# A change to a kernel

A Trainium2 kernel in raw Bass for eight cores. Each change is traced through the code before it is run; then its result is given, and at the end why.

## The inputs

From the reference program:

~~~python
D_MODEL = 1024
BATCH = 1
SEQ = 512
DEPTH = 2
N_HEADS = 16
D_NOPE = 64
D_V = 64
D_CQ = 256
D_CKV = 128
IDX_HEADS = 8
IDX_DIM = 64
TOPK_MAX = 256
Q_BLOCK = 128
W_IN_COLS = D_CQ + D_CKV + IDX_DIM + IDX_HEADS
CONV_WIDTH = 31
D_FF = 4 * D_MODEL
NUM_BUCKETS = 32
MAX_EXACT = 16
MAX_DISTANCE = 128
EPS = 1e-6
N_ATTN_LAYERS = (DEPTH + 1) // 2
N_CONV_LAYERS = DEPTH // 2
kernel_name = "dsa_conformer_interleaved_hybrid"
_drawn_inputs = setup_inputs
def setup_inputs(seed: int = 0) -> dict:
    key = jax.random.key(seed)
    ks = iter(jax.random.split(key, 32))
    nrm = lambda shape, scale: jax.random.normal(next(ks), shape, jnp.float32) * scale
    gain = lambda shape: 1.0 + 0.05 * jax.random.normal(next(ks), shape, jnp.float32)
    nA, nB, D = N_ATTN_LAYERS, N_CONV_LAYERS, D_MODEL
    return {
        "x": nrm((BATCH, SEQ, D), 1.0),
        "norm_mix": gain((DEPTH, D)),
        "norm_mlp": gain((DEPTH, D)),
        "norm_final": gain((D,)),
        "rel_bias": nrm((NUM_BUCKETS, N_HEADS), 0.5),
        "attn_w_in": nrm((nA, D, W_IN_COLS), D ** -0.5),
        "attn_q_norm": gain((nA, D_CQ)),
        "attn_kv_norm": gain((nA, D_CKV)),
        "attn_kidx_norm": gain((nA, IDX_DIM)),
        "attn_w_qidx": nrm((nA, D_CQ, IDX_HEADS * IDX_DIM), D_CQ ** -0.5),
        "attn_w_uq": nrm((nA, D_CQ, N_HEADS * D_NOPE), D_CQ ** -0.5),
        "attn_w_uk": nrm((nA, D_CKV, N_HEADS, D_NOPE), D_CKV ** -0.5),
        "attn_w_uv": nrm((nA, D_CKV, N_HEADS, D_V), D_CKV ** -0.5),
        "attn_w_o": nrm((nA, N_HEADS * D_V, D), (N_HEADS * D_V) ** -0.5),
        "conv_w_pw1": nrm((nB, D, 2 * D), D ** -0.5),
        "conv_b_pw1": nrm((nB, 2 * D), 0.02),
        "conv_w_dw": nrm((nB, CONV_WIDTH, D), CONV_WIDTH ** -0.5),
        "conv_b_dw": nrm((nB, D), 0.02),
        "conv_ln_g": gain((nB, D)),
        "conv_ln_b": nrm((nB, D), 0.02),
        "conv_w_pw2": nrm((nB, D, D), D ** -0.5),
        "conv_b_pw2": nrm((nB, D), 0.02),
        "mlp_w_up": nrm((DEPTH, D, D_FF), D ** -0.5),
        "mlp_w_down": nrm((DEPTH, D_FF, D), D_FF ** -0.5),
    }
def setup_inputs(seed=0):
    import zlib
    import numpy as np
    out = dict(_drawn_inputs(seed))
    spreads = {}
    factors = {'attn_kv_norm': 3.133,
     'conv_b_pw1': 6.557,
     'conv_b_dw': 3.889,
     'conv_ln_b': 7.811,
     'conv_b_pw2': 4.455,
     'conv_ln_g': 3.833}
    for name, (base, spread) in spreads.items():
        noise = np.random.default_rng([zlib.crc32(name.encode()), seed]).standard_normal(out[name].shape)
        drawn = base * np.exp(spread * noise) if base else spread * noise
        out[name] = __import__('jax').numpy.asarray(drawn.astype(out[name].dtype))
    for name, factor in factors.items():
        out[name] = (out[name] * factor).astype(out[name].dtype)
    return out
~~~

## The kernel

This version passes the check below. Parts that the changes do not touch are left out, as marked.

~~~python
from contextlib import ExitStack
import concourse.bass as bass
from concourse import mybir
from concourse.alu_op_type import AluOpType as ALU
F32 = mybir.dt.float32
ACT = mybir.ActivationFunctionType
AXIS = mybir.AxisListType
CORES = 8
P = 128
SEQ, D, D_FF = 512, 1024, 4096
KT = D // P
HEADS, D_HEAD = 16, 64
# ... lines 13 to 17 left out
NB, MAX_DISTANCE = 32, 128
TAPS = 31
EPS = 1e-6
MASKED, NOT_YET, TAKEN = -1e30, -3e38, -3.4e38
OWN = SEQ // CORES
HALO = 32
ROWS = OWN + HALO
# ... lines 25 to 32 left out
GROUPS = D_FF // FF
C_WO, C_MLP0 = 0, 4
C_PW1 = C_MLP0 + 8 * GROUPS
# ... lines 36 to 38 left out
RING, EARLY = 18, 10
def mlp_chunk(layer, kind, j):
    first = (C_MLP0, C_MLP1)[layer]
    if kind == "up":
        return first + (4 * j if j < 2 else 8 * j - 8)
# ... lines 44 to 64 stand in the diff
    with ctx:
        def sb(name, shape, dt=F32):
            return ctx.enter_context(nc.sbuf_tensor(name, shape, dt))
        def sem(name):
            return ctx.enter_context(nc.semaphore(name))
        ring = sb("ring", [P, RING, CHUNK])
        attn_b = sb("attn_b", [P, 4096])
        sa = sb("sa", [P, 4096])
        sc = sb("sc", [P, 5120])
        x = sb("x", [ROWS, D])
# ... lines 75 to 81 stand in the diff
        attn_a = ring[:, EARLY:RING, :].rearrange("p c n -> p (c n)")
        band = tiles(attn_a[0:ROWS, 0:HEADS * BAND], BAND)
        ckv = tiles(attn_a[:, 3584:4096], P)
        lg = tiles(attn_a[0:ROWS, 4096:4096 + HEADS * SEQ], SEQ)
        val = tiles(attn_a[:, 12288:16384], HEADS * D_HEAD)
# ... lines 87 to 92 left out
        cq, kid, kidT = sa[0:ROWS, 1344:1600], tiles(sa[:, 1600:2112], P), sa[:, 2112:2624]
        relu_s = tiles(sa[0:ROWS, 2624:3648], SEQ)
        score = sc[0:ROWS, 0:512]
        pT, oT, o = tiles(sc[:, 1536:2304], KB * ROWS), tiles(sc[:, 3840:4608], ROWS), tiles(sc[0:ROWS, 512:768], P)
        caus = sc[0:ROWS, 4608:5120]
# ... lines 98 to 115 stand in the diff
        y = sc[0:OWN, 3584:4608]
        v5, ms9, v10, r10 = small[:, 0:5], small[:, 5:14], small[:, 14:24], small[:, 24:34]
        sso = small[0:ROWS, 34:35]
        wsc = small[0:ROWS, 40:48]
        m8 = small[0:ROWS, 48:56]
# ... lines 121 to 127 stand in the diff
        (vec_in, own_in, xo_in, rel_in, caus_in, wq_in, wu_in, rev_out, band_in, bias_in, out_done, const_rdy,
         win_rdy, sqk_rdy, ssum_add, ss_mm, rev_mm, rev_rdy, kv_mm, own_mm, stat_rdy, own_stat, ckv_rdy,
# ... lines 130 to 138 stand in the diff
                "kv_mm", "own_mm", "stat_rdy", "own_stat", "ckv_rdy", "kid_rdy", "cq_rdy", "kT_mm", "kT_rdy",
                "cqT_mm", "cqT_rdy", "qi_mm", "qi_rdy", "qh_mm", "qh_rdy", "sc_mm", "sc_relu", "sc_acc", "taken",
# ... lines 141 to 150 stand in the diff
            return vec[:, v + k:v + k + 1]
        def at(c):
            return ring[:, c % RING, :]
        def chunk_wait(engine, c):
            engine.wait_ge(ring_in[c % RING], 16 * (c // RING + 1))
        def product_wait(engine, layer, kind, j):
# ... lines 157 to 168 stand in the diff
            elif c >= EARLY + 6:
                sp.wait_ge(pv_mm, HEADS)
            elif c >= EARLY + 2:
                sp.wait_ge(pt_mm, 4 * (c - EARLY - 1))
            elif c >= EARLY:
                sp.wait_ge(kT_mm, 2)
                sp.wait_ge(bias_added, HEADS)
        block = ctx.enter_context(nc.Block())
        @block.sync
        def _(sp):
            sp.dma_start(vec[:, :], vectors).then_inc(vec_in, 16)
            for i, (first, end) in enumerate(X_PARTS):
                sp.dma_start(xkT[:, first:end, :], keys_t[:, first:end, :]).then_inc(x_in[i], 16)
                sp.dma_start(win[:, first:end, :], w_in[:, first:end, :]).then_inc(x_in[i], 16)
                if i == 1:
                    sp.dma_start(xoT[:, :, :], own_t).then_inc(own_in, 16)
            sp.dma_start(x[:, :], own_x).then_inc(xo_in, 16)
            sp.dma_start(wqidx[:, :, :], w_qidx).then_inc(wq_in, 16)
            sp.dma_start(wuq[:, :, :], w_uq).then_inc(wu_in, 16)
            sp.dma_start(caus, causal).then_inc(caus_in, 16)
            sp.dma_start(wuk[:, :, :], w_uk).then_inc(wu_in, 16)
            sp.dma_start(wuv, w_uv).then_inc(wu_in, 16)
            sp.wait_ge(rev_rdy, 1)
            sp.dma_start(rev_dram.ap(), revs).then_inc(rev_out, 16)
            sp.wait_ge(rev_out, 16)
            skewed = bass.AP(tensor=rev_dram, offset=0, ap=[[1, ROWS], [REV, HEADS], [1, BAND]])
            sp.dma_start(band[:, :, :], skewed).then_inc(band_in, 16)
            for c in range(CHUNKS):
                slot_free(sp, c)
# ... lines 198 to 204 stand in the diff
            sp.dma_start(out, y).then_inc(out_done, 16)
            sp.wait_ge(out_done, 16)
        @block.gpsimd
        def _(pool):
            pool.memset(ident[:, :], 0.0).then_inc(const_rdy, 1)
            pool.memset(ones[:, :], 1.0).then_inc(const_rdy, 1)
            pool.wait_ge(const_rdy, 2)
            pool.affine_select(out=ident[:, :], in_=ident[:, :], compare_op=ALU.not_equal, fill=1.0, base=0,
                               pattern=[[-1, P]], channel_multiplier=1).then_inc(const_rdy, 1)
            for k in range(KT):
                pool.wait_ge(sqk_rdy, k + 1)
                if k == 0:
                    pool.tensor_scalar(ssum, sqk[:, 0, :], 1.0, 1.0, ALU.mult, ALU.mult).then_inc(ssum_add, 1)
                else:
                    pool.wait_ge(ssum_add, k)
                    pool.tensor_tensor(ssum, ssum, sqk[:, k % 2, :], ALU.add).then_inc(ssum_add, 1)
            pool.wait_ge(band_in, 16)
# ... lines 222 to 236 stand in the diff
            def square_root(dst, src):
                roots[0] += 1
                act.wait_ge(inv_rdy, roots[0])
                act.activation(dst, src, ACT.Sqrt).then_inc(root_rdy, 1)
            act.dma_start(relb, rel_bias).then_inc(rel_in, 16)
            act.dma_start(onehot, buckets).then_inc(rel_in, 16)
            def load_table(function):
                tables[0] += 1
                act.activation(small[:, 231:232], ones[:, 0:1], function).then_inc(table_rdy, 1)
                act.wait_ge(table_rdy, tables[0])
            tables = [0]
            act.wait_ge(const_rdy, 2)
            load_table(ACT.Sqrt)
            for k in range(KT):
# ... lines 251 to 253 left out
                act.activation(sqk[:, k % 2, :], xkT[:, k, :], ACT.Square, scale=D ** -0.5).then_inc(sqk_rdy, 1)
            act.wait_ge(xo_in, 16)
            act.activation(junk[0:ROWS, :], x[:, :], ACT.Square, scale=D ** -0.5, accum_out=sso).then_inc(own_stat, 1)
# ... lines 257 to 263 left out
            act.wait_ge(ones_rdy, 2)
# ... lines 265 to 268 left out
            for b in range(KB):
                act.activation(ckv[:, b, :], ps[:, b, 0:D_CKV], ACT.Copy, scale=r10[:, b:b + 1]).then_inc(ckv_rdy, 1)
            act.wait_ge(kT_mm, 1)
            act.activation(ckvT, ps[:, 6, :], ACT.Copy, scale=col(V_KVN)).then_inc(kT_rdy, 1)
            act.wait_ge(qi_mm, 1)
            act.activation(qiT.rearrange("p k n -> p (k n)"), ps[:, 4, 0:4 * ROWS], ACT.Copy).then_inc(qi_rdy, 1)
            def queries(n):
                act.wait_ge(qh_mm, n + 1)
                act.activation(qhT[:, 4 * n:4 * n + 4, :].rearrange("p k n -> p (k n)"), ps[:, 1 + n, 0:4 * ROWS], ACT.Copy,
                               scale=D_HEAD ** -0.5).then_inc(qh_rdy, 1)
# ... lines 279 to 303 left out
            for t in range(HEADS + 5):
# ... lines 305 to 309 left out
                if 0 <= h < HEADS:
# ... lines 311 to 313 left out
                    act.activation(pT[:, h % 2, :], ps[:, h % 2, 0:KB * ROWS], ACT.Copy).then_inc(pt_rdy, 1)
                if t % 2 == 0 and t >= 6:
                    pair = (t - 6) // 2
                    act.wait_ge(ot_mm, pair + 1)
                    act.activation(oT[:, pair, :], ps[:, 4 + pair % 2, 0:ROWS], ACT.Copy).then_inc(ot_rdy, 1)
            def norm_stat(n, rows):
                act.wait_ge(x_rdy, 2 * n + 2)
                act.activation(squares[0:rows, :] if n else junk[0:rows, :], x[0:rows, :], ACT.Square, scale=D ** -0.5,
                               accum_out=ms[n][0:rows, :]).then_inc(ss_rdy, 1)
            def mlp(layer):
# ... lines 324 to 343 left out
                take_hidden(0)
                for j in range(GROUPS):
                    if j + 2 < GROUPS:
                        take_rows(j + 2)
                    if j + 1 < GROUPS:
# ... lines 349 to 389 stand in the diff
                act.activation(dsq[:, t], dev[:, t], ACT.Square, scale=D ** -0.5).then_inc(dsq_rdy, 1)
            load_table(ACT.Sqrt)
            square_root(root, inv)
            load_table(ACT.Silu)
            for k in range(KT):
                t = slice(OWN * k, OWN * k + OWN)
                act.wait_ge(z_rdy, k // HALF + 1)
                act.activation(sz[:, t], z[:, t], ACT.Silu, scale=col(V_LNG, k), bias=col(V_LNB, k)).then_inc(silu_rdy, 1)
# ... lines 398 to 406 left out
            act.wait_ge(rr_rdy, 4)
            act.activation(y[:, 512:1024], y[:, 512:1024], ACT.Copy, scale=rr[3][0:OWN, :]).then_inc(y_rdy, 1)
        @block.vector
        def _(dve):
            links = [0]
            def link(ins):
                links[0] += 1
                ins.then_inc(chain, 1)
                dve.wait_ge(chain, links[0])
# ... lines 416 to 424 left out
            def row_inverse_root(dst, mean_square, rows):
                v = v10[0:rows, 0:1]
                link(dve.tensor_scalar(v, mean_square, EPS, None, ALU.add))
                return inverse_root(dst, v, inv10[0:rows, 0:1], root10[0:rows, 0:1], step10[0:rows, 0:1])
# ... lines 429 to 434 stand in the diff
                dve.tensor_scalar(win[:, k, :], win[:, k, :], col(V_MIX0, k), None, ALU.mult).then_inc(win_rdy, 1)
            dve.wait_ge(own_stat, 1)
            dve.wait_ge(ones_rdy, 3)
            dve.tensor_scalar(v10[0:ROWS, 9:10], sso, EPS, None, ALU.add)
# ... lines 439 to 450 left out
            for ins in own_scaled:
                ins.then_inc(cq_rdy, 1)
# ... lines 453 to 455 left out
            for n in range(2):
                dve.tensor_scalar(cqT[:, n, :], ps[:, 5, 128 * n:128 * n + ROWS], col(V_QN, n), None, ALU.mult).then_inc(
                    cqT_rdy, 1)
            for b in range(KB):
                dve.wait_ge(ckv_rdy, b + 1)
                dve.tensor_scalar(tiles(kid[:, b, :], IDX_DIM), ps[:, b, D_CKV:KV_COLS].unsqueeze(1).to_broadcast([P, 2, IDX_DIM]),
                                  r10[:, 4 + b:5 + b], None, ALU.mult).then_inc(kid_rdy, 1)
            dve.wait_ge(kT_mm, 2)
            dve.tensor_scalar(kidT, ps[:, 7, :], col(V_KIN), None, ALU.mult).then_inc(kT_rdy, 1)
# ... lines 465 to 482 left out
            for t in range(HEADS + 4):
# ... lines 484 to 489 left out
                if t % 2 == 1 and t >= 5:
                    pair = (t - 5) // 2
                    two = slice(2 * pair, 2 * pair + 2)
# ... lines 493 to 498 left out
                    dve.tensor_tensor(tiles(o[:, pair % 2, :], D_HEAD), tiles(ps[0:ROWS, 2 + pair % 2, 0:P], D_HEAD),
                                      rsum[:, two].unsqueeze(2).to_broadcast([ROWS, 2, D_HEAD]), ALU.mult).then_inc(o_rdy, 1)
            dve.wait_ge(halo_mm, 1)
# ... lines 502 to 504 left out
            dve.wait_ge(used, C_MLP0)
            for half in range(2):
                t = slice(512 * half, 512 * half + 512)
                dve.tensor_tensor(x[0:OWN, t], own_half(half), x[0:OWN, t], ALU.add).then_inc(x_rdy, 1)
            def scaled_tiles(n, dst, rows, gain):
                for half in range(2):
                    dve.wait_ge(xt_mm, 2 * n + half + 1)
                    four = slice(4 * half, 4 * half + 4)
                    dve.tensor_tensor(dst[:, four, :], tiles(ps[:, 2 + half, 0:4 * rows], rows),
                                      vec[:, gain + 4 * half:gain + 4 * half + 4].unsqueeze(2).to_broadcast([P, 4, rows]),
                                      ALU.mult).then_inc(xg_rdy, 1)
# ... lines 516 to 518 left out
            dve.reciprocal(rr[0], ms[0]).then_inc(rr_rdy, 1)
            dve.wait_ge(rr_rdy, 1)
            dve.wait_ge(halo_mm, 2)
# ... lines 522 to 526 left out
            for half in range(2):
                t = slice(512 * half, 512 * half + 512)
                dve.scalar_tensor_tensor(x[0:OWN, t], own_half(half), rr[0][0:OWN, :], x[0:OWN, t], ALU.mult,
                                         ALU.add).then_inc(x_rdy, 1)
# ... lines 531 to 609 stand in the diff
            link(dve.tensor_scalar(mean, ps[:, 4, 0:OWN], 1.0 / D, None, ALU.mult))
            for half in range(2):
                t = slice(HALF * OWN * half, HALF * OWN * (half + 1))
                dve.tensor_tensor(tiles(dev[:, t], OWN), tiles(conv[:, t], OWN), over(mean, HALF), ALU.subtract).then_inc(
# ... lines 614 to 618 left out
            for half in range(2):
                t = slice(HALF * OWN * half, HALF * OWN * (half + 1))
                zt = tiles(z[:, t], OWN)
                dve.tensor_tensor(zt, tiles(dev[:, t], OWN), over(rstd, HALF), ALU.mult).then_inc(z_rdy, 1)
            dve.wait_ge(bp2_add, 1)
            dve.wait_ge(used, C_MLP1)
            for half in range(2):
                t = slice(512 * half, 512 * half + 512)
                dve.tensor_tensor(x[0:OWN, t], own_half(half), x[0:OWN, t], ALU.add).then_inc(x_rdy, 1)
# ... lines 628 to 630 left out
            dve.reciprocal(rr[2][0:OWN, :], ms[2][0:OWN, :]).then_inc(rr_rdy, 1)
            dve.wait_ge(rr_rdy, 3)
            product_wait(dve, 1, "down", GROUPS - 1)
            for half in range(2):
                t = slice(512 * half, 512 * half + 512)
                dve.scalar_tensor_tensor(x[0:OWN, t], own_half(half), rr[2][0:OWN, :], x[0:OWN, t], ALU.mult,
                                         ALU.add).then_inc(x_rdy, 1)
            dve.wait_ge(nfin_in, 16)
# ... lines 639 to 649 left out
        def _(pe):
            def keep_clock(pause, bank):
                for _ in range(PAUSES[pause]):
                    pe.matmul(ps[:, bank, 0:P], ones[:, :], ones[:, :], start=True, stop=True)
# ... lines 654 to 747 left out
            def own_product(side, w, bank, first, last):
                n = w.shape[1] // 2
                for half in range(2):
                    mm = pe.matmul(ps[OWN * half:OWN * half + OWN, bank, 0:n], side, w[:, n * half:n * half + n],
                                   start=first, stop=last)
                return mm
            def halo_product(side, w, bank, first, last):
                n = w.shape[1] // 4
                for q in range(4):
                    mm = pe.matmul(ps[HALO * q:HALO * q + HALO, bank, 0:n], side, w[:, n * q:n * q + n], start=first, stop=last)
                return mm
            def out_product(pair):
# ... lines 760 to 762 left out
                w, first, last = tiles(at(c), D)[:, pair % 2, :], pair == 0, pair == KT - 1
# ... lines 764 to 802 left out
            def product(c, own, halo, own_bank, halo_bank, first, last):
                chunk_wait(pe, c)
                w = tiles(at(c), D)
                def own_rows():
                    own_product(own[0], w[:, 0, :], own_bank, first, False)
                    return own_product(own[1], w[:, 1, :], own_bank, False, last)
                def halo_rows():
                    halo_product(halo[0], w[:, 0, :], halo_bank, first, False)
                    return halo_product(halo[1], w[:, 1, :], halo_bank, False, last)
# ... lines 812 to 822 left out
            def mlp(layer):
                xs = x3g if layer else xg
                def up(j):
# ... lines 826 to 828 left out
                    for part in range(4):
                        if j == 0 and part % 2 == 0:
                            pe.wait_ge(xg_rdy, 4 * layer + part // 2 + 1)
                        two = [xs[:, 2 * part + i, :] for i in range(2)]
# ... lines 833 to 845 left out
                def own_side(j, f):
                    first = P * (f % 4) + OWN * (f // 4)
                    return hid_own[j % 2][:, first:first + OWN]
                def halo_side(j, f):
                    first = P * (f % 2) + HALO * (f // 2)
                    return hid_halo[j % 2][:, first:first + HALO]
                def down(j):
                    pe.wait_ge(hid_rdy, GROUPS * layer + j + 1)
                    for part in range(4):
                        two = range(2 * part, 2 * part + 2)
# ... lines 856 to 860 left out
                by_feature(0)
                for j in range(GROUPS):
                    if j + 2 < GROUPS:
                        up(j + 2)
# ... lines 865 to 921 stand in the diff
            for half in range(2):
                pe.wait_ge(dsq_rdy, half + 1)
                last = pe.matmul(ps[:, 5, 0:HALF * OWN], ones[:, :], dsq[:, HALF * OWN * half:HALF * OWN * (half + 1)],
                                 start=half == 0, stop=half == 1)
            last.then_inc(var_mm, 1)
            keep_clock("gated rows", 0)
            for part in range(4):
                pe.wait_ge(silu_rdy, 2 * part + 2)
# ... lines 930 to 934 left out
def kernel(**inputs):
# ... lines 936 to 954 left out
    weights = _np.stack(
# ... lines 956 to 958 left out
    def cols(v):
        return v.reshape(-1, P).T
    w_in = a["attn_w_in"][0]
    c_q, c_kv, k_idx, w_idx = _np.split(w_in, [D_CQ, D_CQ + D_CKV, D_CQ + D_CKV + IDX_DIM], axis=1)
# ... lines 963 to 969 stand in the diff
                    * (NB - near)).astype(_np.int32)
    bucket = _np.where(dist < near, dist, _np.minimum(large, NB - 1))
    buckets = (bucket[None, :] == _np.arange(NB)[:, None]).astype(_np.float32)
    buckets[NB - 1] -= 1.0
    shared = {
        "w_in": by_partition(_np.concatenate([c_kv, k_idx, c_q, w_idx], axis=1)),
        "rel_bias": _np.ascontiguousarray(a["rel_bias"]), "buckets": buckets,
# ... lines 977 to 983 stand in the diff
    maps = []
    for core in range(CORES):
        newest = OWN * core + OWN - 1
        keys = _np.zeros((SEQ, D), _np.float32)
# ... lines 988 to 990 left out
        visible = (slots[None, :] <= SEQ - 1 - rows[:, None]) & (token[None, :] >= 0)
        halo = _np.full((P, 1), 1.0 if core else 0.0, _np.float32)
        maps.append({"keys_t": by_partition(keys.T), "own_t": by_partition(own.T), "own_x": own,
                     "causal": _np.where(visible, 0.0, NOT_YET).astype(_np.float32),
# ... lines 995 to 1001 stand in the diff
    r = _run(nc, maps, core_ids=list(range(CORES)))
    return _np.concatenate([r.results[c]["out"][::-1] for c in range(CORES)])[None]
~~~

## The check

Each version is built for the chip and then run in the instruction-level simulator with its race detector on. The run must end, and the outputs must be finite and agree with the reference within bounds. A version can fail by a data race, a semaphore race, a deadlock, NaN or inf, wrong values, a read of memory that it has not written, or a refusal by the build. The simulator fills memory that was never written with NaN and refuses most reads of bytes that still belong to an earlier tile. The race detector takes semaphore waits and drains, with what follows from them, as order. Queue order serves between TensorE's matmuls and transposes, except in the row-tile case below; on another engine it does not order a compute instruction's write after an earlier compute instruction's read, whatever the distance. It also counts as data races, when nothing orders them, two engines on one PSUM bank and 32-partition quadrant, reads included; two matmuls from different row tiles of one tiling mode into one bank and quadrant; and two Pool instructions in which different Q7 cores both read or both write the same 16 partitions, the cores being counted from each operand's start partition. A wait on an engine's compute instruction covers its earlier compute instructions. Most reads of SBUF or PSUM bytes last written under another tensor's name are refused, padding included.

## Change 1, to the kernel above

~~~diff
--- before.py
+++ after.py
@@ -44,21 +44,15 @@
     return first + min(8 * j + 12, 8 * GROUPS - 4 * (GROUPS - j))
 V_MIX0, V_MLP0, V_MIX1, V_MLP1, V_QN, V_BDW, V_LNG, V_LNB, V_DW = 0, 8, 16, 24, 32, 34, 42, 50, 58
 V_KVN = V_DW + KT * TAPS
-V_KIN, V_HALO, V_ALL = V_KVN + 1, V_KVN + 2, V_KVN + 3
-BATCH = 4
-TAP_GROUPS, FIRST_SUMMED = 4, 2
-SCALAR_BATCHES = ((1, 3, 5, 7), (1, 3, 5, 7), (1, 3), (1, 3, 7))
-VECTOR_BATCHES = (((0,), (2,), (4,), (6,)), ((0,), (2,), (4,), (6,)), ((0, 2), (4, 6), (5, 7)), ((0, 2), (4, 5, 6)))
-SUM_ORDER = {2: ("v0", "s0", "v1", "s1", "v2"), 3: ("s0", "v0", "s1", "s2", "v1")}
-SCALAR_DONE = [sum(len(b) for b in SCALAR_BATCHES[:g]) for g in range(TAP_GROUPS)]
-VECTOR_DONE = {2: 0, 3: len(VECTOR_BATCHES[2])}
-def summed(g, name):
-    return (len(SUM_ORDER[2]) if g == 3 else 0) + SUM_ORDER[g].index(name) + 1
-TAP_STEPS = 11
+V_KIN, V_PW1 = V_KVN + 1, V_KVN + 2
+V_HALO, V_ALL = V_PW1 + 2 * KT, V_PW1 + 2 * KT + 1
+UNITS, BATCH, BATCHES, ACT_PLACES = 4, 2, 6, 16
+ACT_TAPS = BATCH * BATCHES
 HALF = KT // 2
 PAUSES = {"first inputs": 8, "projection norms": 9, "key latents": 4, "index queries": 6, "exponentials": 8,
-          "first probabilities": 3, "deviations": 5, "gated rows": 14, "second pointwise sums": 8}
-def program(nc, keys_t, own_t, own_x, causal, vectors, w_in, rel_bias, buckets, w_qidx, w_uq, w_uk, w_uv, b_pw1,
+          "first probabilities": 3, "deviations": 5, "gated rows": 14, "second pointwise sums": 8,
+          "attention's sums": 8, "first MLP's sums": 7}
+def program(nc, keys_t, own_t, own_x, causal, vectors, w_in, rel_bias, buckets, w_qidx, w_uq, w_uk, w_uv,
             b_pw2, norm_final, weights, out):
     rev_dram = nc.dram_tensor("reversed_bias", (HEADS, REV), F32, kind="Internal")
     ctx = ExitStack()
@@ -75,7 +69,7 @@
         vec = sb("vec", [P, V_ALL])
         ident = sb("ident", [P, P])
         ones = sb("ones", [P, P])
-        small = sb("small", [P, 240])
+        pick, small = sb("pick", [ROWS, P]), sb("small", [P, 240])
         ps = ctx.enter_context(nc.psum_tensor("ps", [P, 8, 512], F32))
         def tiles(ap, n):
             return ap.rearrange("p (k n) -> p k n", n=n)
@@ -98,18 +92,16 @@
         sqk, ssum = tiles(sc[:, 0:1024], SEQ), sc[:, 1024:1536]
         junk = sc[:, 2304:3328]
         relb, onehot, revs = sc[0:NB, 3328:3344], sc[0:NB, 3344:3344 + REV], sc[0:HEADS, 3840:3840 + REV]
-        bp1, bp2, nfin = tiles(sa[0:ROWS, 0:2048], 512), sa[0:OWN, 2048:3072], sa[0:OWN, 3072:4096]
+        bp2, nfin = sa[0:OWN, 2048:3072], sa[0:OWN, 3072:4096]
         relu_own, relu_halo = tiles(attn_b[:, 0:1024], 512), tiles(attn_b[:, 1024:1536], 256)
         hid_own = [attn_b[:, 1536 + 512 * b:2048 + 512 * b] for b in range(2)]
         hid_halo = [attn_b[:, 2560 + 256 * b:2816 + 256 * b] for b in range(2)]
         xg = tiles(sc[:, 1024:1792], ROWS)
-        h3T, ag, u = tiles(sc[:, 1792:2560], ROWS), tiles(sc[0:ROWS, 2560:3584], 512), tiles(sc[0:ROWS, 3584:4096], 256)
+        h3T = tiles(sc[:, 1792:2560], ROWS)
+        glu_own, glu_halo = tiles(sc[:, 2560:3072], 256), tiles(sc[:, 3072:3328], P)
+        gate = sc[:, 3328:3712].rearrange("p (b m n) -> p b m n", b=2, n=ROWS)
         uT, conv, dev, dsq = tiles(sc[:, 4096:4864], ROWS), sc[:, 0:512], sc[:, 512:1024], sc[:, 1024:1536]
-        act_taps, tap_sums, dve_taps = ([attn_b[:, 512 * i:512 * i + 512].rearrange("p (m j n) -> p m j n", m=2, n=OWN)
-                                         for i in r] for r in (range(4), range(4, 6), range(6, 8)))
-        extra_taps = sc[:, 1792:2304].rearrange("p (m j n) -> p m j n", m=2, n=OWN)
-        vec_taps = {2: (*tap_sums, dve_taps[0]), 3: (dve_taps[1], act_taps[3])}
-        further_taps = {2: dve_taps[1], 3: extra_taps}
+        act_taps = [attn_b[:, 256 * i:256 * i + 256].rearrange("p (m j n) -> p m j n", m=2, n=OWN) for i in range(ACT_PLACES)]
         z, sz, squares = sc[:, 2560:3072], sc[:, 3072:3584], sc[:, 2560:3584]
         x3g = tiles(sc[:, 1536:2048], OWN)
         last_squares = tiles(sc[0:OWN, 0:1024], 512)
@@ -121,7 +113,7 @@
         rmax, nmax, sums, rsum = (small[0:ROWS, 56 + 16 * i:72 + 16 * i] for i in range(4))
         ms, rr = [small[0:ROWS, 120 + i:121 + i] for i in range(4)], [small[0:ROWS, 124 + i:125 + i] for i in range(4)]
         ms3 = [small[0:OWN, 222 + i:223 + i] for i in range(2)]
-        mean = small[:, 128:192]
+        mean, rr2 = small[:, 128:192], small[:, 232:234]
         inv, root, step = (sc[:, 1536 + OWN * i:1536 + OWN * i + OWN] for i in range(3))
         inv10, root10, step10 = (small[:, 192 + 10 * i:202 + 10 * i] for i in range(3))
         variance, rstd = sc[:, 1728:1792], sc[:, 4608:4672]
@@ -130,9 +122,9 @@
          kid_rdy, cq_rdy, kT_mm, kT_rdy, cqT_mm, cqT_rdy, qi_mm, qi_rdy, qh_mm, qh_rdy, sc_mm, sc_relu, sc_acc, taken,
          mask_rdy, ql_mm, ql_rdy, lg_mm, lg_rdy, bias_added, lgd_rdy, nm_rdy, ex_rdy, rc_rdy, pt_mm, pt_rdy, pv_mm,
          o_rdy, ot_mm, ot_rdy, x_rdy, ss_rdy, rr_rdy, used, xt_mm, xg_rdy, relu_rdy, hid_rdy, ht_mm,
-         halo_mm, chain, ag_rdy, sig_rdy, u_rdy, ut_mm, ut_rdy, tap, mean_mm, dev_rdy, dsq_rdy,
+         halo_mm, chain, glu_mm, glu_own_rdy, glu_halo_rdy, gate_rdy, u_rdy, ut_mm, tap, mean_mm, dev_rdy, dsq_rdy,
          var_mm, z_rdy, silu_rdy, bp2_add, table_rdy, act_taps_rdy, conv_rdy, val_mm, val_rdy, inv_rdy, root_rdy,
-         ones_rdy, y_rdy, nfin_in, batch_summed, vec_taps_rdy) = (
+         ones_rdy, y_rdy, nfin_in, batch_summed, pick_rdy, pick_mm, rr2_rdy) = (
             sem(name) for name in (
                 "vec_in", "own_in", "xo_in", "rel_in", "caus_in", "wq_in", "wu_in", "rev_out", "band_in", "bias_in",
                 "out_done", "const_rdy", "win_rdy", "sqk_rdy", "ssum_add", "ss_mm", "rev_mm", "rev_rdy",
@@ -141,10 +133,10 @@
                 "mask_rdy", "ql_mm", "ql_rdy", "lg_mm", "lg_rdy", "bias_added", "lgd_rdy", "nm_rdy", "ex_rdy",
                 "rc_rdy", "pt_mm", "pt_rdy", "pv_mm", "o_rdy", "ot_mm", "ot_rdy", "x_rdy", "ss_rdy", "rr_rdy",
                 "used", "xt_mm", "xg_rdy", "relu_rdy", "hid_rdy", "ht_mm",
-                "halo_mm", "chain", "ag_rdy", "sig_rdy", "u_rdy", "ut_mm", "ut_rdy", "tap", "mean_mm",
+                "halo_mm", "chain", "glu_mm", "glu_own_rdy", "glu_halo_rdy", "gate_rdy", "u_rdy", "ut_mm", "tap", "mean_mm",
                 "dev_rdy", "dsq_rdy", "var_mm", "z_rdy", "silu_rdy", "bp2_add", "table_rdy", "act_taps_rdy",
                 "conv_rdy", "val_mm", "val_rdy", "inv_rdy", "root_rdy", "ones_rdy", "y_rdy", "nfin_in",
-                "batch_summed", "vec_taps_rdy"))
+                "batch_summed", "pick_rdy", "pick_mm", "rr2_rdy"))
         x_in = [sem(f"x_in{i}") for i in range(len(X_PARTS))]
         ring_in = [sem(f"ring_in{i}") for i in range(RING)]
         def col(v, k=0):
@@ -157,12 +149,11 @@
             engine.wait_ge(used, mlp_chunk(layer, kind, j) + 4)
         def own_half(half):
             return ps[OWN * half:OWN * half + OWN, 6, :]
-        def tap_added(g, number):
-            return TAP_STEPS * g + (3, 7, 9, 11)[number]
-        def batch_sums(g):
-            return ps[:, 4 + g, :].rearrange("p (m j n) -> p m j n", m=2, n=OWN)
-        def in_batch(b):
-            return min(BATCH, TAPS - BATCH * b)
+        def unit_sums(g):
+            return ps[:, 6 + g % 2, 0:256].rearrange("p (m j n) -> p m j n", m=2, n=OWN)
+        def values_and_gates(g):
+            return ps[:, 4 + g % 2, 0:4 * ROWS].rearrange("p (m s n) -> p m s n", m=2, n=ROWS)
+        U_STEPS = 3
         def slot_free(sp, c):
             if c >= RING:
                 sp.wait_ge(used, c - RING + 1)
@@ -198,7 +189,6 @@
                 sp.dma_start(at(c), weights[c]).then_inc(ring_in[c % RING], 16)
                 if c == C_MLP0 + 12:
                     sp.wait_ge(x_rdy, 2)
-                    sp.dma_start(bp1.rearrange("p k n -> p (k n)"), b_pw1.to_broadcast([ROWS, 2 * D])).then_inc(bias_in, 16)
                     sp.dma_start(bp2, b_pw2.to_broadcast([OWN, D])).then_inc(bias_in, 16)
                     sp.dma_start(nfin, norm_final.to_broadcast([OWN, D])).then_inc(nfin_in, 16)
             sp.wait_ge(y_rdy, 2)
@@ -222,15 +212,10 @@
             for h in range(HEADS):
                 pool.wait_ge(lg_rdy, h + 1)
                 pool.tensor_tensor(lg[:, h, NEAR:SEQ], lg[:, h, NEAR:SEQ], band[:, h, :], ALU.add).then_inc(bias_added, 1)
-            pool.wait_ge(bias_in, 32)
+            pool.wait_ge(bias_in, 16)
             pool.wait_ge(xt_mm, 4)
             pool.wait_ge(ss_rdy, 2)
             pool.tensor_tensor(x[0:OWN, :], x[0:OWN, :], bp2, ALU.add).then_inc(bp2_add, 1)
-            for g in range(4):
-                pool.wait_ge(sig_rdy, g + 1)
-                if g >= 2:
-                    pool.wait_ge(ut_mm, g - 1)
-                pool.tensor_tensor(u[:, g % 2, :], ag[:, g % 2, 0:256], ag[:, g % 2, 256:512], ALU.mult).then_inc(u_rdy, 1)
         @block.scalar
         def _(act):
             roots = [0]
@@ -349,41 +334,43 @@
                         take_hidden(j + 1)
             norm_stat(0, ROWS)
             mlp(0)
+            load_table(ACT.Sqrt)
             norm_stat(1, ROWS)
             square_root(root10[0:ROWS, 0:1], inv10[0:ROWS, 0:1])
-            def gate(g):
-                act.wait_ge(ag_rdy, g + 1)
-                act.activation(ag[:, g % 2, 256:512], ag[:, g % 2, 256:512], ACT.Sigmoid).then_inc(sig_rdy, 1)
+            load_table(ACT.Sigmoid)
+            def scale_rows(g):
+                act.wait_ge(used, C_PW1 + 2 * g + 2)
+                act.wait_ge(rr2_rdy, 1)
+                if g >= 2:
+                    act.wait_ge(ut_mm, g - 1)
+                act.activation(glu_own[:, g % 2, :], ps[:, g % 2, 0:256], ACT.Copy, scale=rr2[:, 0:1]).then_inc(glu_own_rdy, 1)
+            def gates(g):
+                act.wait_ge(ut_mm, g + 1)
+                if g >= 2:
+                    act.wait_ge(u_rdy, U_STEPS * (g - 1))
+                for m in range(2):
+                    act.activation(gate[:, g % 2, m, :], values_and_gates(g)[:, m, 1, :], ACT.Sigmoid,
+                                   bias=col(V_PW1 + KT, 2 * g + m)).then_inc(gate_rdy, 1)
             def multiply_taps(g, number):
-                b = SCALAR_BATCHES[g][number]
-                if g > FIRST_SUMMED:
-                    if number < len(SCALAR_BATCHES[g - 1]):
-                        act.wait_ge(batch_summed, summed(g - 1, f"s{number}"))
-                elif g:
-                    act.wait_ge(tap, tap_added(g - 1, number))
+                batch = BATCHES * g + number
+                if batch >= ACT_PLACES:
+                    act.wait_ge(batch_summed, batch - ACT_PLACES + 1)
                 for m in range(2):
-                    for i in range(BATCH * b, BATCH * b + in_batch(b)):
-                        w = col(V_DW, TAPS * (2 * g + m) + i)
-                        first = number == i - BATCH * b == 0
-                        last = act.activation(act_taps[number][:, m, i - BATCH * b, :], uT[:, 2 * g + m, i:i + OWN],
-                                              ACT.Identity, scale=w, bias=col(V_BDW, 2 * g + m) if first else 0.0)
+                    for j in range(BATCH):
+                        i = BATCH * number + j
+                        last = act.activation(act_taps[batch % ACT_PLACES][:, m, j, :], uT[:, 2 * g + m, i:i + OWN], ACT.Identity,
+                                              scale=col(V_DW, TAPS * (2 * g + m) + i), bias=0.0 if i else col(V_BDW, 2 * g + m))
                 last.then_inc(act_taps_rdy, 1)
-            gate(0)
-            def take_gated(g):
-                act.wait_ge(ut_mm, g + 1)
-                half = tiles(ps[:, 2 + g % 2, 0:2 * ROWS], ROWS)
-                two = slice(2 * g, 2 * g + 2)
-                act.activation(uT[:, two, 0:OWN], half[:, :, 0:OWN], ACT.Copy).then_inc(ut_rdy, 1)
-                act.activation(uT[:, two, OWN:ROWS], half[:, :, OWN:ROWS], ACT.Copy, scale=col(V_HALO)).then_inc(ut_rdy, 1)
-            take_gated(0)
-            for g in range(4):
-                act.wait_ge(ut_rdy, 2 * g + 2)
-                for number in range(len(SCALAR_BATCHES[g])):
+            scale_rows(0)
+            gates(0)
+            for g in range(UNITS):
+                act.wait_ge(u_rdy, U_STEPS * (g + 1))
+                for number in range(BATCHES):
                     multiply_taps(g, number)
-                    if number == min(2, len(SCALAR_BATCHES[g]) - 1) and g < TAP_GROUPS - 1:
-                        gate(g + 1)
-                if g < TAP_GROUPS - 1:
-                    take_gated(g + 1)
+                    if number == BATCHES - 2 and g < UNITS - 1:
+                        scale_rows(g + 1)
+                if g < UNITS - 1:
+                    gates(g + 1)
             for half in range(2):
                 t = slice(HALF * OWN * half, HALF * OWN * (half + 1))
                 act.wait_ge(dev_rdy, half + 1)
@@ -429,6 +416,11 @@
             dve.memset(v10[:, 9:10], 1.0).then_inc(ones_rdy, 1)
             dve.memset(ms9[:, 8:9], 1.0).then_inc(ones_rdy, 1)
             dve.memset(v5[:, 4:5], 1.0).then_inc(ones_rdy, 1)
+            dve.wait_ge(const_rdy, 3)
+            dve.tensor_copy(tiles(pick[0:OWN, :], OWN), ident[0:OWN, 0:OWN].unsqueeze(1).to_broadcast([OWN, 2, OWN])).then_inc(
+                pick_rdy, 1)
+            dve.tensor_copy(tiles(pick[OWN:ROWS, :], HALO),
+                            ident[OWN:ROWS, OWN:ROWS].unsqueeze(1).to_broadcast([HALO, 4, HALO])).then_inc(pick_rdy, 1)
             dve.wait_ge(vec_in, 16)
             for k in range(KT):
                 dve.wait_ge(x_in[X_PART[k]], 32)
@@ -531,79 +523,57 @@
             scaled_tiles(1, h3T, ROWS, V_MIX1)
             dve.wait_ge(ss_rdy, 2)
             row_inverse_root(rr[1], ms[1], ROWS).then_inc(rr_rdy, 1)
-            dve.wait_ge(rr_rdy, 2)
-            dve.wait_ge(bias_in, 32)
-            def gates(g):
-                dve.wait_ge(used, C_PW1 + 2 * g + 2)
+            dve.wait_ge(pick_mm, 1)
+            dve.tensor_copy(rr2, ps[:, 7, 0:2]).then_inc(rr2_rdy, 1)
+            dve.wait_ge(rr2_rdy, 1)
+            def scale_halo(g):
+                dve.wait_ge(glu_mm, g + 1)
                 if g >= 2:
-                    dve.wait_ge(u_rdy, g - 1)
-                dve.scalar_tensor_tensor(ag[:, g % 2, :], ps[0:ROWS, g % 2, :], rr[1], bp1[:, g, :], ALU.mult,
-                                         ALU.add).then_inc(ag_rdy, 1)
-            def windows(g, b):
-                n = in_batch(b)
-                w = uT[:, 2 * g:2 * g + 2, BATCH * b:BATCH * b + OWN]
-                weights_of = tiles(vec[:, V_DW + 2 * g * TAPS:V_DW + (2 * g + 2) * TAPS], TAPS)[:, :, BATCH * b:BATCH * b + n]
-                return (bass.AP(tensor=w.tensor, offset=w.offset, ap=[w.ap[0], w.ap[1], [1, n], w.ap[2]]),
-                        weights_of.unsqueeze(3).to_broadcast([P, 2, n, OWN]))
-            def convolve(g):
-                sums, first = tap_sums[g % 2], TAP_STEPS * g
-                def multiply(number, dst):
-                    dve.tensor_tensor(dst, *windows(g, VECTOR_BATCHES[g][number][0]), ALU.mult).then_inc(tap, 1)
-                def add(products, after):
-                    dve.wait_ge(tap, first + after)
-                    n = products.shape[2]
-                    dve.tensor_tensor(sums[:, :, 0:n, :], sums[:, :, 0:n, :], products, ALU.add).then_inc(tap, 1)
-                def add_scalar_taps(number, after):
-                    dve.wait_ge(act_taps_rdy, SCALAR_DONE[g] + number + 1)
-                    add(act_taps[number][:, :, 0:in_batch(SCALAR_BATCHES[g][number]), :], after)
-                dve.wait_ge(ut_rdy, 2 * g + 2)
-                multiply(0, sums)
-                multiply(1, dve_taps[0])
-                add_scalar_taps(0, 1)
-                multiply(2, dve_taps[1])
-                add(dve_taps[0], 3)
-                dve.wait_ge(tap, first + 5)
-                multiply(3, dve_taps[0])
-                add_scalar_taps(1, 5)
-                gates(g + 1)
-                add(dve_taps[1], 7)
-                add_scalar_taps(2, 8)
-                add(dve_taps[0], 9)
-                add_scalar_taps(3, 10)
-                dve.wait_ge(tap, first + TAP_STEPS)
-                dve.tensor_reduce(tiles(conv, OWN)[:, 2 * g:2 * g + 2, :], sums.rearrange("p m j n -> p m n j"), AXIS.X,
-                                  ALU.add).then_inc(conv_rdy, 1)
-            def take_sums(g):
-                dve.wait_ge(batch_summed, summed(g, SUM_ORDER[g][-1]))
-                dve.tensor_reduce(tiles(conv, OWN)[:, 2 * g:2 * g + 2, :], batch_sums(g).rearrange("p m j n -> p m n j"), AXIS.X,
-                                  ALU.add).then_inc(conv_rdy, 1)
-            def multiply_for_sums(g):
-                dve.wait_ge(ut_rdy, 2 * g + 2)
-                for number, batches in enumerate(VECTOR_BATCHES[g]):
-                    dst, further = vec_taps[g][number], further_taps[g]
-                    if g == 3 and number == 0:
-                        dve.wait_ge(vec_taps_rdy, VECTOR_DONE[3])
-                    if number:
-                        dve.wait_ge(vec_taps_rdy, VECTOR_DONE[g] + number)
-                    last = dve.tensor_tensor(dst, *windows(g, batches[0]), ALU.mult)
-                    for b in batches[1:]:
-                        n = in_batch(b)
-                        link(dve.tensor_tensor(further[:, :, 0:n, :], *windows(g, b), ALU.mult))
-                        last = dve.tensor_tensor(dst[:, :, 0:n, :], dst[:, :, 0:n, :], further[:, :, 0:n, :], ALU.add)
-                        if b != batches[-1]:
-                            link(last)
-                    last.then_inc(vec_taps_rdy, 1)
-                    if g == FIRST_SUMMED and number == 0:
-                        gates(g + 1)
-                    if g > FIRST_SUMMED and number == 0:
-                        take_sums(FIRST_SUMMED)
-            gates(0)
-            for g in range(FIRST_SUMMED):
-                convolve(g)
-            dve.wait_ge(conv_rdy, FIRST_SUMMED)
-            for g in range(FIRST_SUMMED, TAP_GROUPS):
-                multiply_for_sums(g)
-            take_sums(TAP_GROUPS - 1)
+                    dve.wait_ge(ut_mm, g - 1)
+                dve.tensor_scalar(glu_halo[:, g % 2, :], ps[:, 2 + g % 2, 0:P], rr2[:, 1:2], None, ALU.mult).then_inc(
+                    glu_halo_rdy, 1)
+            def gate_values(g):
+                for m in range(2):
+                    dve.wait_ge(gate_rdy, 2 * g + m + 1)
+                    dve.scalar_tensor_tensor(uT[:, 2 * g + m, :], values_and_gates(g)[:, m, 0, :], col(V_PW1, 2 * g + m),
+                                             gate[:, g % 2, m, :], ALU.add, ALU.mult).then_inc(u_rdy, 1)
+                dve.wait_ge(u_rdy, U_STEPS * g + 2)
+                rows = uT[:, 2 * g:2 * g + 2, OWN:ROWS]
+                dve.tensor_scalar(rows, rows, col(V_HALO), None, ALU.mult).then_inc(u_rdy, 1)
+            taps_added = [0]
+            def add_taps(g, taps):
+                for i in taps:
+                    for m in range(2):
+                        t = 2 * g + m
+                        total, window = conv[:, OWN * t:OWN * t + OWN], uT[:, t, i:i + OWN]
+                        if i == ACT_TAPS:
+                            ins = dve.tensor_scalar(total, window, col(V_DW, TAPS * t + i), None, ALU.mult)
+                        else:
+                            dve.wait_ge(tap, taps_added[0] - 1)
+                            ins = dve.scalar_tensor_tensor(total, window, col(V_DW, TAPS * t + i), total, ALU.mult, ALU.add)
+                        ins.then_inc(tap, 1)
+                        taps_added[0] += 1
+            def add_unit_sums(g):
+                dve.wait_ge(batch_summed, BATCHES * (g + 1))
+                dve.wait_ge(tap, 2 * (TAPS - ACT_TAPS) * (g + 1))
+                total = tiles(conv[:, 2 * OWN * g:2 * OWN * g + 2 * OWN], OWN)
+                link(dve.tensor_tensor(total, total, unit_sums(g)[:, :, 0, :], ALU.add))
+                dve.tensor_tensor(total, total, unit_sums(g)[:, :, 1, :], ALU.add).then_inc(conv_rdy, 1)
+            scale_halo(0)
+            gate_values(0)
+            early = ACT_TAPS + 10
+            for g in range(UNITS):
+                dve.wait_ge(u_rdy, U_STEPS * (g + 1))
+                add_taps(g, range(ACT_TAPS, early))
+                if g >= 2:
+                    add_unit_sums(g - 2)
+                if g < UNITS - 1:
+                    scale_halo(g + 1)
+                add_taps(g, range(early, TAPS))
+                if g < UNITS - 1:
+                    gate_values(g + 1)
+            add_unit_sums(UNITS - 2)
+            add_unit_sums(UNITS - 1)
             def over(t, n):
                 return t.unsqueeze(1).to_broadcast([P, n, OWN])
             dve.wait_ge(mean_mm, 1)
@@ -865,57 +835,79 @@
                     if j + 1 < GROUPS:
                         by_feature(j + 1)
                     down(j)
+            keep_clock("attention's sums", 0)
             transposed_rows(0, ROWS)
             mlp(0)
+            keep_clock("first MLP's sums", 0)
             transposed_rows(1, ROWS)
-            def gated_tiles(g):
-                pe.wait_ge(u_rdy, g + 1)
+            def first_pointwise(g):
+                def own_rows(part):
+                    for t in range(4):
+                        k = 4 * part + t
+                        last = own_product(h3T[:, k, 0:OWN], tiles(at(C_PW1 + 2 * g + part), 512)[:, t, :], g % 2, k == 0, k == KT - 1)
+                        if g and k == 1:
+                            by_channel(g - 1)
+                    return last
+                def halo_rows(part):
+                    for t in range(4):
+                        k = 4 * part + t
+                        last = halo_product(h3T[:, k, OWN:ROWS], tiles(at(C_PW1 + 2 * g + part), 512)[:, t, :], 2 + g % 2, k == 0,
+                                            k == KT - 1)
+                    return last
                 if g >= 2:
-                    pe.wait_ge(ut_rdy, 2 * g - 2)
-                for t in range(2):
-                    last = pe.transpose(ps[:, 2 + g % 2, ROWS * t:ROWS * t + ROWS], u[:, g % 2, P * t:P * t + P],
-                                        ident[0:ROWS, 0:ROWS])
+                    pe.wait_ge(glu_own_rdy, g - 1)
+                    pe.wait_ge(glu_halo_rdy, g - 1)
+                if g == 0:
+                    pe.wait_ge(xg_rdy, 3)
+                chunk_wait(pe, C_PW1 + 2 * g)
+                own_rows(0)
+                halo_rows(0).then_inc(used, 1)
+                if g == 0:
+                    pe.wait_ge(xg_rdy, 4)
+                chunk_wait(pe, C_PW1 + 2 * g + 1)
+                halo_rows(1).then_inc(glu_mm, 1)
+                if g == 0:
+                    pe.wait_ge(pick_rdy, 2)
+                    pe.wait_ge(rr_rdy, 2)
+                    pe.matmul(ps[:, 7, 0:1], pick[0:OWN, :], rr[1][0:OWN, :], start=True, stop=True)
+                    pe.matmul(ps[:, 7, 1:2], pick[OWN:ROWS, :], rr[1][OWN:ROWS, :], start=True, stop=True).then_inc(pick_mm, 1)
+                own_rows(1).then_inc(used, 1)
+            def by_channel(g):
+                pe.wait_ge(glu_own_rdy, g + 1)
+                pe.wait_ge(glu_halo_rdy, g + 1)
+                if g >= 2:
+                    pe.wait_ge(u_rdy, U_STEPS * (g - 1))
+                dst = values_and_gates(g)
+                for m in range(2):
+                    pe.transpose(dst[:, m, :, 0:OWN], glu_own[:, g % 2, P * m:P * m + P], tiles(ident[:, :], OWN))
+                last = pe.transpose(dst[:, :, :, OWN:ROWS].rearrange("p m s n -> p s m n"), glu_halo[:, g % 2, :],
+                                    ident.rearrange("p (s m n) -> p s m n", s=2, m=2))
                 last.then_inc(ut_mm, 1)
+            def sum_taps(g, numbers):
+                for number in numbers:
+                    batch = BATCHES * g + number
+                    pe.wait_ge(act_taps_rdy, batch + 1)
+                    if g >= 2 and number == 0:
+                        pe.wait_ge(conv_rdy, g - 1)
+                    pe.matmul(unit_sums(g), ident[:, :], act_taps[batch % ACT_PLACES], start=number == 0,
+                              stop=number == BATCHES - 1).then_inc(batch_summed, 1)
             def mean_sums(g):
                 pe.wait_ge(conv_rdy, g + 1)
                 for m in range(2 * g, 2 * g + 2):
                     last = pe.matmul(ps[:, 4, 0:OWN], ones[:, :], conv[:, OWN * m:OWN * m + OWN], start=m == 0,
                                      stop=m == KT - 1)
                 return last
-            for g in range(4):
-                if g >= 2:
-                    pe.wait_ge(ag_rdy, g - 1)
-                for part in range(2):
-                    c = C_PW1 + 2 * g + part
-                    if g == 0:
-                        pe.wait_ge(xg_rdy, 3 + part)
-                    chunk_wait(pe, c)
-                    for t in range(4):
-                        k = 4 * part + t
-                        if k == 2 and g:
-                            gated_tiles(g - 1)
-                        last = pe.matmul(ps[0:ROWS, g % 2, :], h3T[:, k, :], at(c)[:, 512 * t:512 * t + 512],
-                                         start=k == 0, stop=k == KT - 1)
-                    last.then_inc(used, 1)
-            def sum_batch(g, name):
-                number = int(name[1])
-                if name[0] == "s":
-                    pe.wait_ge(act_taps_rdy, SCALAR_DONE[g] + number + 1)
-                    batch, taps = act_taps[number], in_batch(SCALAR_BATCHES[g][number])
-                else:
-                    pe.wait_ge(vec_taps_rdy, VECTOR_DONE[g] + number + 1)
-                    batch, taps = vec_taps[g][number], in_batch(VECTOR_BATCHES[g][number][0])
-                first, last = (summed(g, SUM_ORDER[g][i]) for i in (0, -1))
-                pe.matmul(batch_sums(g)[:, :, 0:taps, :], ident[:, :], batch[:, :, 0:taps, :], start=summed(g, name) == first,
-                          stop=summed(g, name) == last).then_inc(batch_summed, 1)
-            for n, name in enumerate(SUM_ORDER[2]):
-                sum_batch(2, name)
-                if n == 1:
-                    gated_tiles(3)
+            for g in range(3):
+                first_pointwise(g)
+            sum_taps(0, range(BATCHES))
+            first_pointwise(3)
+            sum_taps(1, range(2))
+            by_channel(3)
+            sum_taps(1, range(2, BATCHES))
+            sum_taps(2, range(BATCHES))
             mean_sums(0)
             mean_sums(1)
-            for name in SUM_ORDER[3]:
-                sum_batch(3, name)
+            sum_taps(3, range(BATCHES))
             mean_sums(2)
             mean_sums(3).then_inc(mean_mm, 1)
             keep_clock("deviations", 0)
@@ -963,7 +955,7 @@
     vectors = [cols(a["norm_mix"][0]), cols(a["norm_mlp"][0]), cols(a["norm_mix"][1]), cols(a["norm_mlp"][1]),
                cols(a["attn_q_norm"][0]), cols(a["conv_b_dw"][0]), cols(a["conv_ln_g"][0]), cols(a["conv_ln_b"][0]),
                a["conv_w_dw"][0][::-1].T.reshape(KT, P, TAPS).transpose(1, 0, 2).reshape(P, KT * TAPS),
-               cols(a["attn_kv_norm"][0]), _np.concatenate([a["attn_kidx_norm"][0]] * 2)[:, None]]
+               cols(a["attn_kv_norm"][0]), _np.concatenate([a["attn_kidx_norm"][0]] * 2)[:, None], cols(a["conv_b_pw1"][0])]
     dist = _np.maximum(ROWS - 1 + MAX_DISTANCE - _np.arange(REV), 0)
     near = NB // 2
     large = near + (_np.log(_np.maximum(dist, 1).astype(_np.float32) / near) / _np.float32(_math.log(MAX_DISTANCE / near))
@@ -977,7 +969,6 @@
         "w_qidx": by_partition(a["attn_w_qidx"][0]), "w_uq": by_partition(a["attn_w_uq"][0]),
         "w_uk": by_partition(a["attn_w_uk"][0].transpose(1, 2, 0).reshape(HEADS * D_HEAD, D_CKV)),
         "w_uv": _np.ascontiguousarray(a["attn_w_uv"][0].reshape(D_CKV, HEADS * D_HEAD)),
-        "b_pw1": _np.ascontiguousarray(a["conv_b_pw1"][0].reshape(2, 4, 256).transpose(1, 0, 2)).reshape(1, 2 * D),
         "b_pw2": _np.ascontiguousarray(a["conv_b_pw2"]), "norm_final": a["norm_final"].reshape(1, D), "weights": weights}
     xs = a["x"][0]
     rows, slots = _np.arange(ROWS), _np.arange(SEQ)
@@ -995,7 +986,7 @@
                      "vectors": _np.ascontiguousarray(_np.concatenate(vectors + [halo], axis=1)), **shared})
     nc = _bacc.Bacc("TRN2", target_bir_lowering=False, num_devices=1)
     names = ("keys_t", "own_t", "own_x", "causal", "vectors", "w_in", "rel_bias", "buckets", "w_qidx", "w_uq",
-             "w_uk", "w_uv", "b_pw1", "b_pw2", "norm_final", "weights")
+             "w_uk", "w_uv", "b_pw2", "norm_final", "weights")
     args = [nc.dram_tensor(n, maps[0][n].shape, _mybir.dt.float32, kind="ExternalInput").ap() for n in names]
     args.append(nc.dram_tensor("out", (OWN, D), _mybir.dt.float32, kind="ExternalOutput").ap())
     program(nc, *args)
~~~

### Trace

**Step 1. The diff in order, no judgement.**
- Constants: `V_PW1` is added, `V_HALO`/`V_ALL` move, `UNITS, BATCH, BATCHES, ACT_PLACES = 4, 2, 6, 16`, and there are two new pauses. `b_pw1` leaves the arguments.
- SBUF: new `pick` [96, 128], `rr2 = small[:, 232:234]`. In `sc`, `glu_own` 2560:3072, `glu_halo` 3072:3328, `gate` 3328:3712. In `attn_b`, sixteen `act_taps` places.
- Semaphores: `glu_mm`, `glu_own_rdy`, `glu_halo_rdy`, `gate_rdy`, `pick_*`, `rr2_rdy` replace `ag_rdy`, `sig_rdy`, `ut_rdy`, `vec_taps_rdy`.
- PSUM views: `unit_sums` in banks 6/7, `values_and_gates` in banks 4/5.
- SP: the `bp1` load goes. Pool: `bias_in` 16, gating removed.
- ACT: `scale_rows`, `gates`, new `multiply_taps`.
- DVE: `pick` copies, `rr2`, `scale_halo`, `gate_values`, `add_taps`, `add_unit_sums`.
- PE: two `keep_clock` calls, `first_pointwise` (banks 0/1 own, 2/3 halo, 7 for `pick`), `by_channel`, `sum_taps`.
- Host: `cols(conv_b_pw1)` is appended.

**Step 2. Space and vector columns.** `V_DW` = 58, so `V_KVN` = 306, `V_KIN` = 307, `V_PW1` = 308, `V_HALO` = 324, `V_ALL` = 325. The host appends 16 columns after `V_KIN`, then `halo`, which matches. Taking CHUNK as 2048 (two `D` rows per chunk), bytes per partition are 147456 + 16384 + 16384 + 20480 + 4096 + 1300 + 3·512 + 960 = 208596. The SBUF page of the Trainium skill puts about 208 KiB, 212992, as usable. It fits.

**Step 3. `pick` and `rr2`.** `pick[0:OWN]` holds the 64-identity twice and `pick[OWN:ROWS]` the 32-identity four times. DVE waits `const_rdy` 3, which covers `affine_select`. PE waits `pick_rdy` 2 and `rr_rdy` 2. The result is `rr2[64s+n, 0] = rr[1][n]` and `rr2[32q+n, 1] = rr[1][64+n]`, as wanted. The second matmul's `start=True` clears bits in bank 7, not the data of column 0.

Do the two matmuls collide as row tiles? One has K = 64 at partition 0, the other K = 32 at partition 64. Those are row tiles of different sizes, hence different tiling modes, and the check names row tiles of one mode. A small doubt stays.

**Step 4. First pointwise product.** `own_product` puts values (columns 0:256) on partitions 0-63 and gates on 64-127 of bank g%2. `halo_product` puts q = 2s+m on partitions 32q of bank 2+g%2. For g = 0, bank 2 still holds the transposed rows until `xg_rdy` 3, which PE awaits first; bank 3 is written only at g = 1, after `xg_rdy` 4. `halo_rows(1)` increments `glu_mm`, and only ACT reads banks 0/1 while only DVE reads 2/3. At g = 2, `glu_own_rdy` 1 and `glu_halo_rdy` 1 free banks 0 and 2. `used` rises after the last reader of each chunk. Closed.

**Step 5. SBUF reuse.** `glu_own` and `glu_halo` overlay `squares`, last written by `norm_stat(1)`. DVE waits `ss_rdy` 2, and ACT waits `rr2_rdy`, which follows it. For g = 2, both writers wait `ut_mm` 1, so the earlier transposes have read. The order holds.

**Step 6. `by_channel`.** Own transposes give out[ch, s, n] = `glu_own[64s+n, ch]`. The halo output is permuted to (s, m, n), which is q's order. Banks 4/5 are reused at g = 2 after `u_rdy` 3, which is after both engines' reads of unit 0. Whether the handle `ident` accepts `.rearrange` unsliced is not settled by the code; the language's slicing example does call it on a tensor.

**Step 7. Reading banks 4/5.** Do ACT and DVE meet there? ACT runs

`for m in range(2): act.activation(gate[:, g % 2, m, :], values_and_gates(g)[:, m, 1, :], ACT.Sigmoid, ...).then_inc(gate_rdy, 1)`

and DVE runs

`dve.wait_ge(gate_rdy, 2 * g + m + 1)` followed by `dve.scalar_tensor_tensor(uT[:, 2 * g + m, :], values_and_gates(g)[:, m, 0, :], ...)`.

Unit 0, bank 4: ACT's m = 0 reads columns 96:192 and raises `gate_rdy` to 1. ACT's m = 1 reads columns 288:384 of the same bank, with no wait before it. DVE's m = 0 waits only for `gate_rdy` 1 and then reads columns 0:96 of bank 4, on all 128 partitions.

Nothing puts ACT's m = 1 read before or after DVE's m = 0 read. ACT's only waits in `gates(0)` are `ut_mm` 1, already met. DVE's wait for 2 comes after its first read. The two are different engines on one bank and all four quadrants. The PSUM page states that ScalarE-read against VectorE-read raises `PSUM_COLLISION`, even at disjoint columns. The check counts reads too.

Could an incidental order save it? DVE's preceding instructions are `scale_halo(0)` and `rr2`, both earlier; ACT's m = 1 depends on neither finishing later. At g = 1 (bank 5) and g = 2, 3 the pair repeats; the `u_rdy` wait at g = 2 concerns unit 0 only. The missing order is in the code on every schedule, and in time the two start almost together: ACT's second sigmoid runs just as the first's increment releases DVE. The key latents, by contrast, give DVE its bank b only after ACT's copy from that bank.

**Step 8. Remaining places.** `multiply_taps`: batches 0-15 need no wait; batch 16 (g = 2, number 4) waits `batch_summed` 1, batch 23 waits 8. `sum_taps(2)` reuses bank 6 after `conv_rdy` 1, which follows both of DVE's reads of unit 0. `add_taps` covers taps 12 to 30, 38 `tap` increments per unit, equal to `2 * (TAPS - ACT_TAPS)`; each wait is two additions back, the same channel tile.

For deadlock: `sum_taps(0)` needs `act_taps_rdy` 6; `first_pointwise(3)` holds `by_channel(2)`, needing `scale_rows(2)` and `scale_halo(2)`, issued during unit 1's taps and free of unit 2. `by_channel(3)` needs `scale_rows(3)`, issued after batch 16, whose wait `sum_taps(0)` has met. No cycle.

The new `keep_clock` calls write bank 0 after ACT's last read of it as far as printed; parts of `mlp` are left out.

**Step 9. Weighing.** Values, layouts and slot waits trace correctly. The fault is step 7: from unit 0 on, ACT's second sigmoid and DVE's first gated product read one PSUM bank with nothing ordering them. It is certain in the code, ahead of the lesser doubts of steps 3 and 6. The forecast is a data race reported on bank 4.

Verdict before the run: it fails with a data race (chance of passing: 6 in 100).

### Result

The version failed with a data race.

~~~text
PsumBankConflict: PSUM bank conflict (core 0): DVE READ(ps) and the earlier Activation READ(ps) both use PSUM bank 4, partitions 0-31, and nothing orders them: the earlier instruction is Activation instruction #131 and engine DVE is only synchronized with Activation instructions through #130.
Prior Instruction I-578 : ACT Activation out=[dt.float32@sc_set+3424:[[5120, 128], [1, 96]]] in=[dt.float32@ps_set+2336:[[4096, 128], [1, 96]], dt.float32@vec_set+317:[[325, 128], [1, 1]], 1, 0] func=ActivationFunctionType.Sigmoid  update:S[gate_rdy]++1
Current Instruction I-1082 : DVE TensorScalarPtr wait:S[gate_rdy]>=1 out=[dt.float32@sc_set+4096:[[5120, 128], [1, 96]]] in=[dt.float32@ps_set+2048:[[4096, 128], [1, 96]], dt.float32@vec_set+308:[[325, 128], [1, 1]], dt.float32@sc_set+3328:[[5120, 128], [1, 96]]] op0=AluOpType.add reverse0=False op1=AluOpType.mult reverse1=False apply_transpose=False is_tensor_scalar_addr=False is_scalar_tensor_tensor=True is_tensor_tensor_scan=False negate_second_output=False  update:S[u_rdy]++1
~~~

## Trying a fix

Step 7 found this fault. Activation instruction #131 is `gates(0)`'s m = 1 sigmoid, reading `ps` from 2336 in bank 4; DVE's m = 0 product reads from 2048 after `gate_rdy` 1, which covers only #130. Waiting for both sigmoids before either product cures all four units.

~~~diff
--- before.py
+++ after.py
@@ -535,5 +535,5 @@
             def gate_values(g):
                 for m in range(2):
-                    dve.wait_ge(gate_rdy, 2 * g + m + 1)
+                    dve.wait_ge(gate_rdy, 2 * g + 2)
                     dve.scalar_tensor_tensor(uT[:, 2 * g + m, :], values_and_gates(g)[:, m, 0, :], col(V_PW1, 2 * g + m),
                                              gate[:, g % 2, m, :], ALU.add, ALU.mult).then_inc(u_rdy, 1)
~~~

Both sigmoids of unit g now precede both DVE reads of its bank. ACT needs only `ut_mm` and an older `u_rdy` to supply the count 2g + 2, so no cycle arises. The next unit's sigmoids use the other bank and follow `u_rdy` 3(g + 1). DVE had already passed the `rr2` copy, which eases the doubt about bank 7. A later fault in the tap sums or left-out lines remains possible, but the printed waits support a pass. Chance of passing: 88 in 100.

The patched version passed the check.

The pass confirms that step 7's pair was what failed the check; the patched version was not run on a chip. The patch cures the fault and gives up the overlap of a unit's first product with its second sigmoid. The forecast's "needs only `ut_mm` and an older `u_rdy`" is false: through queue order `gates(3)` also follows `batch_summed` 2, `used` and `rr2_rdy`, still without a cycle. No other printed place had to be mended for the check to pass.

## Why change 1 failed

The deciding rule is in the check and on the PSUM page of the Trainium skill: reads by two engines of one bank and quadrant need an order even at different columns. Before the change the sigmoid worked on `ag` in SBUF, and DVE alone read the product banks while ACT alone read the transposed ones. A chip would be exposed too: that page measured such pairs of reads raising `PSUM_COLLISION` and mostly returning wrong data.

The trace in hindsight. Step 7 decided it and holds. Recounted and agreeing: `V_ALL` 325, which is the row step of `vec` in the message, 38 `tap` increments per unit, batch 16 waiting for 1 and batch 23 for 8.

The doubts of step 3 (the two `pick` matmuls) and step 6 (`ident.rearrange`) stand unchanged in the patched version, so neither fails the check; what a chip does with the first is not run. Step 2 guessed CHUNK, on which its 208596 bytes rest, and step 8's bank 0 remark rests partly on left-out `mlp` lines. The near-simultaneous start in step 7 is an inference that the finding does not need.

To carry over. When two engines use one PSUM bank, check every pair of their accesses that share a 32-partition quadrant, reads included: one of the two must be ordered before the other. A wait for the instruction that makes the operand leaves that engine's later accesses to the bank unordered.
